# A change to a kernel

A Trainium2 kernel in Tile. Each change is traced through the code before it is run; then its result is given, and at the end why.

## The inputs

From the reference program:

~~~python
D_MODEL = 1024
BATCH = 1
SEQ = 256
DEPTH = 2
HEAD_DIM = 64
GROUP_HEADS = 4
GROUP_WIDTH = GROUP_HEADS * HEAD_DIM
N_GROUPS = 4
D_MIX = N_GROUPS * GROUP_WIDTH
NSA_HEADS = GROUP_HEADS
GDN_HEADS = GROUP_HEADS
MLSTM_HEADS = GROUP_HEADS
CMP_STRIDE = 16
CMP_BLOCK = 2 * CMP_STRIDE
CMP_HIDDEN = 256
SLC_BLOCK = 64
N_SLC = 16
N_LOCAL_SLC = 2
WINDOW = 512
Q_BLOCK = 128
FORCE = 1e6
N_BUCKETS = 32
MAX_DISTANCE = 128
SC_WIDTH = 3
GDN_CONV = 4
GDN_CHUNK = 64
MLSTM_CHUNK = 64
D_FF = 2816
N_SUBLAYERS = 3
EPS = 1e-6
D_IN = sum(s for _, s in IN_LAYOUT)
N_META = 16
N_EVEN = (DEPTH + 1) // 2
N_ODD = DEPTH // 2
LRU_WIDTH = D_MODEL // 2
LRU_HEADS = 4
LRU_HEAD_DIM = LRU_WIDTH // LRU_HEADS
CONV_WIDTH = 4
LRU_C = 8.0
MLA_HEADS = 8
MLA_NOPE = 64
MLA_ROPE = 32
MLA_V = 64
MLA_Q_RANK = D_MODEL // 4
MLA_KV_RANK = D_MODEL // 8
ATTN_BLOCK = 128
EVEN_IN = 2 * LRU_WIDTH + MLA_Q_RANK + MLA_KV_RANK + MLA_ROPE
EVEN_MIX = LRU_WIDTH + MLA_HEADS * MLA_V
RET_HEADS = 4
def setup_inputs(seed=0):
    out = dict(first_inputs(seed))
    for name, value in second_inputs(seed + 1).items():
        if name != "x":
            out[name + "_2"] = value
    return out
def setup_inputs(seed=0):
    import zlib
    import numpy as np
    out = dict(_drawn_inputs(seed))
    spreads = {}
    factors = {'norm_g': 3.759,
     'b_in': 3.134,
     'q_norm_g': 8.0,
     'k_norm_g': 8.0,
     'cmp_pos': 2.871,
     'gdn_A_log': 3.621,
     'gdn_norm_g': 8.0,
     'mlstm_norm_g': 8.0,
     'mix_norm_g': 7.314,
     'ev_conv_b_2': 3.943,
     'ev_b_rg_a_2': 47.018,
     'ev_b_rg_x_2': 26.474,
     'ev_q_norm_g_2': 8.0,
     'ev_kv_norm_g_2': 8.0}
    for name, (base, spread) in spreads.items():
        noise = np.random.default_rng([zlib.crc32(name.encode()), seed]).standard_normal(out[name].shape)
        drawn = base * np.exp(spread * noise) if base else spread * noise
        out[name] = jnp.asarray(drawn.astype(out[name].dtype))
    for name, factor in factors.items():
        out[name] = (out[name] * factor).astype(out[name].dtype)
    return out
~~~

## The kernel

This version passes the check below. Parts that the changes do not touch are left out, as marked.

~~~python
import math
from contextlib import ExitStack
import numpy as np
import concourse.bass as bass
import concourse.tile as tile
from concourse import mybir
F32 = mybir.dt.float32
F32R = mybir.dt.float32r
AF = mybir.ActivationFunctionType
ALU = mybir.AluOpType
AX = mybir.AxisListType
PSUM = bass.MemoryType.PSUM
DRAM = bass.MemoryType.DRAM
P = 128
D = 1024
T = 256
KD = 8
FT = 22
EPS = 1e-6
# ... lines 20 to 30 stand in the diff
    b = w[k0 * P:k1 * P][:, cols]
    n = b.shape[1]
    return np.ascontiguousarray(b.reshape(k1 - k0, P, n).transpose(1, 0, 2)).reshape(P, -1)
def colvec(v):
    return np.ascontiguousarray(v.reshape(-1, P).T)
class Plan:
    def __init__(self):
        self.chunks = []
        self.cols = []
        self.rows = []
    def chunk(self, key, a):
        self.chunks.append((key, a))
    def col(self, key, a):
        assert a.shape[0] == P
        self.cols.append((key, a.reshape(P, -1)))
    def row(self, key, a):
        self.rows.append((key, a.reshape(-1)))
class Banks:
    def __init__(self, pool, **names):
        self.pool, self.names = pool, names
        self.at = dict.fromkeys(names, 0)
    def tile(self, shape, dtype, name, bufs=None):
        tags = self.names[name]
        tag = tags[self.at[name] % len(tags)]
        self.at[name] += 1
        return self.pool.tile(shape, dtype, name=name, tag=f"banks_{tag}", bufs=1 if tag in "xy" else 2)
# ... lines 57 to 63 stand in the diff
            self.chunk[k] = (o, n)
            o += P * n
        self.keep = ctx.enter_context(tc.tile_pool(name="keep", bufs=1))
        self.wp = ctx.enter_context(tc.tile_pool(name="wp", bufs=1))
        self.pp = ctx.enter_context(tc.tile_pool(name="pp", bufs=1, space=PSUM))
        self.ones = self.keep.tile([P, P], F32, name="ones")
        nc.vector.memset(self.ones, 1.0)
        self.eps = {}
        for e in (EPS, EPS2):
            c = self.keep.tile([P, 1], F32, name=f"eps{len(self.eps)}")
# ... lines 74 to 86 stand in the diff
            o += c
        self.rows_ap, self.row_at, o = rows_ap, {}, 0
        for k, c in rows:
            self.row_at[k] = (o, c)
            o += c
    def col(self, k, i=None, n=1):
        o, c = self.col_at[k]
        return self.cols[:, o:o + c] if i is None else self.cols[:, o + i:o + i + n]
    def load_rows(self, pool, first, last):
        o = self.row_at[first][0]
        n = sum(self.row_at[last]) - o
        self.row0 = o
        self.rows = pool.tile([P, n], F32, name="rows")
        self.nc.sync.dma_start(self.rows, bass.AP(tensor=self.rows_ap.tensor, offset=self.rows_ap.offset + o,
                                                  ap=[[0, P], [1, n]]))
    def row(self, k):
        o, c = self.row_at[k]
        return self.rows[:, o - self.row0:o - self.row0 + c]
    def raw(self, key, pool, name, bufs):
        o, n = self.chunk[key]
        t = pool.tile([P, n], F32, name=name, bufs=bufs)
        with self.tc.issue_after(self.last(mybir.EngineType.SP)) if self.in_order else ExitStack():
            self.nc.sync.dma_start(t, bass.AP(tensor=self.stream.tensor, offset=self.stream.offset + o,
                                              ap=[[n, P], [1, n]]))
        return t
    def last(self, engine):
        return next(i for i in reversed(self.nc.cur_bb.bb.instructions) if i.engine == engine)
    def split(self, src, hi, lo, pool=False):
        self.nc.scalar.activation(hi, src, AF.Copy)
        (self.nc.gpsimd if pool else self.nc.vector).tensor_tensor(lo, src, hi.bitcast(F32), op=ALU.subtract)
    def weights(self, key, pool=False, raw=None):
        n = self.chunk[key][1]
        if raw is None:
            raw = self.raw(key, self.wp, "wraw", WRAW)
        hi = self.wp.tile([P, n], F32R, name="whi", bufs=4)
        lo = self.wp.tile([P, n], F32R, name="wlo", bufs=4)
        self.split(raw, hi, lo, pool)
        return hi, lo
    def mm(self, ps, w, x, kw, start, stop):
        wh, wl = w
        xh, xl = x
        nc = self.nc
        nc.tensor.matmul(ps, wh[:, kw], xh, start=start, stop=False)
# ... lines 130 to 145 stand in the diff
        self.mod.update(zip(rows, ts))
        for m in range(8):
            for t, (l, j) in zip(ts, rows):
                w = self.raw(f"ada{l}_{j}_{m}", pool, name, bufs)
                if piecewise and j % 3 == 0:
                    nc.gpsimd.tensor_tensor(w, w, self.cond, op=ALU.mult)
                    nc.scalar.activation(w, w, AF.Copy, accum_out=t[:, m:m + 1])
                else:
                    with ExitStack() if piecewise else self.tc.issue_after(self.last(mybir.EngineType.DVE)):
                        nc.vector.scalar_tensor_tensor(w, w, 1.0, self.cond, op0=ALU.mult, op1=ALU.mult,
                                                       accum_out=t[:, m:m + 1])
                if piecewise or m == 7:
                    n = slice(m, m + 1) if piecewise else slice(0, 8)
                    o = self.col_at[f"adab{l}"][0] + 8 * j
                    c, b = t[:, n], self.cols[:, o:o + 8][:, n]
                    s, kind = divmod(j, 3)
                    if kind == 1:
                        g = self.col(f"g{l}_{s}")
                        if m == 0 or not piecewise:
                            bg = pool.tile([P, 8], F32, name="bg", bufs=2)
                            nc.vector.scalar_tensor_tensor(bg, self.cols[:, o:o + 8], 1.0, g, op0=ALU.add, op1=ALU.mult)
                        if piecewise:
                            nc.vector.scalar_tensor_tensor(c, c, g[:, n], bg[:, n], op0=ALU.mult, op1=ALU.add)
                        else:
                            nc.vector.tensor_tensor(c, c, g, op=ALU.mult)
                            nc.vector.tensor_tensor(c, c, bg, op=ALU.add)
                    else:
                        nc.vector.tensor_tensor(c, c, b, op=ALU.add)
# ... lines 174 to 179 stand in the diff
        nc.scalar.activation(s, self.x[m], AF.Square)
        if m == 0:
            self.sqa = s
        elif m < 7:
            nc.gpsimd.tensor_tensor(self.sqa, self.sqa, s, op=ALU.add)
        else:
            self.sq7 = s
    def sum_squares(self, st):
        self.nc.tensor.matmul(st, self.ones, self.sqa, start=True, stop=False)
        self.nc.tensor.matmul(st, self.ones, self.sq7, start=False, stop=True)
        with self.ln_exp():
            self.rstd = self.rstd_of(st, T, 1.0 / D, EPS)
    def scaled(self, m, l, s):
# ... lines 193 to 199 stand in the diff
                                       op0=ALU.mult, op1=ALU.subtract)
    def shift(self, m, l, s):
        hi, lo = self.early
        self.split(self.mod[l, 3 * s][:, m:m + 1].to_broadcast([P, 2]), hi[:, m, T:], lo[:, m, T:])
    def early_products(self, ws, ps, st, at=3):
        n = ps[0].shape[-1]
        for k in range(KD):
            for w, p in zip(ws, ps):
                self.mm(p, w, [a[:, 0:n] for a in self.u[k]], slice(k * P, (k + 1) * P), k == 0, k == KD - 1)
            if k == at:
                self.sum_squares(st)
    def product(self, ps, w, x, width=P):
        for k in range(KD):
            self.mm(ps, w, x[k], slice(k * width, (k + 1) * width), k == 0, k == KD - 1)
        return ps
    def ln_exp(self):
        if self.foreign:
# ... lines 217 to 220 left out
    def rstd_of(self, ps, n, scale, eps, name="rstd"):
        nc = self.nc
        r = self.work.tile([P, n], F32, name=name, bufs=1)
        nc.scalar.activation(r, ps, AF.Ln, bias=self.eps[eps], scale=scale)
        nc.scalar.activation(r, r, AF.Exp, scale=-0.5)
        return r
    def open1(self, ctx):
        self.keep1 = ctx.enter_context(self.tc.tile_pool(name="keep1", bufs=1))
        self.work = ctx.enter_context(self.tc.tile_pool(name="work1", bufs=2))
        self.early = [a[:, :, 0:T + 2] for a in (self.vhi, self.vlo)]
        self.u = [tuple(a[:, k] for a in self.early) for k in range(KD)]
    def constants1(self, cst_ap, where):
        nc = self.nc
        t = self.keep1.tile([P, cst_ap.shape[1]], F32, name="cst")
        nc.sync.dma_start(t, cst_ap)
        self.cst = {k: t[:, o:o + w] for k, (o, w) in where.items()}
    def norm(self):
        nc, hp = self.nc, self.hp
        A, Bc = self.mod[self.l, 4], self.mod[self.l, 3]
        self.h = []
        for k in range(KD):
            t = self.work.tile([P, T], F32, name="nt", bufs=3)
            nc.vector.scalar_tensor_tensor(t, self.x[k], A[:, k:k + 1], self.rstd, op0=ALU.mult, op1=ALU.mult)
            hi = hp.tile([P, T], F32R, name=f"hhi{k}")
            lo = hp.tile([P, T], F32R, name=f"hlo{k}")
            nc.scalar.activation(hi, t, AF.Identity, bias=Bc[:, k:k + 1])
            nc.vector.scalar_tensor_tensor(lo, t, Bc[:, k:k + 1], hi.bitcast(F32), op0=ALU.add, op1=ALU.subtract)
# ... lines 248 to 266 stand in the diff
        if following:
            self.scaled(m, *following)
# ... lines 269 to 287 stand in the diff
            def gated(m, t, b):
                self.foreign = nc.scalar.activation(t[0], t[0], AF.Silu, bias=b[0])
# ... lines 290 to 374 stand in the diff
        nc.gpsimd.memset(tab, NEG)
        nc.sync.dma_start(tab[0:32, :], t5_ap)
        onehot = sb.tile([33, 384], F32, name="onehot")
# ... lines 378 to 384 stand in the diff
        nc = self.nc
        self.bt = self.keep1.tile([P, 4, T], F32, name="bt")
        self.bc = self.keep1.tile([P, 2, 4, 16], F32, name="bc")
        d = dr.tile([P, 4, 384], F32, name="bdram")
        nc.sync.dma_start(d, self.bv)
        nc.sync.dma_start(self.bt, bass.AP(tensor=d.tensor, offset=d.offset + 127, ap=[[1535, P], [384, 4], [1, T]]))
# ... lines 391 to 395 left out
    def mixer(self, l, ada_jobs=()):
        nc, tc = self.nc, self.tc
        psum = Banks(self.pp, pa="b", pc="c", acc="xy", pd="d")
        with tc.tile_pool(name=f"mx{l}", bufs=1) as mx, tc.tile_pool(name=f"mh{l}", bufs=1) as hp:
# ... lines 400 to 403 left out
            for a, n in ((1, "pa"), (0, "acc"), (2, "acc")):
                ps = self.early_ps[a] = [psum.tile([P, T + 2], F32, name=n, bufs=2) for _ in range(2)]
                keys = [f"wc_{l}_{2 * a + f}" for f in range(2)]
                if a == 1:
                    self.early_products([self.weights(k, True) for k in keys], ps, psum.tile([P, T], F32, name="pc"))
# ... lines 409 to 418 left out
    def weave(self, streams):
        live = [[start, pace, g, None] for g, start, pace in streams]
        while live:
            s = min((s for s in live if s[3] is None or s[3] in self.ready), key=lambda s: s[0])
            at = s[0]
# ... lines 424 to 433 left out
    def outputs(self):
# ... lines 435 to 440 left out
        def products(ks, ms):
            for k in ks:
                if k not in ahead:
                    ahead[k] = self.weights(f"wo_{l}_{k}")
            for m in ms:
                for k in ks:
                    self.mm(acc[m // 2][:, m % 2], ahead[k], self.y[k], slice(m * P, (m + 1) * P),
                            k == OUT_ORDER[0] and m % 2 == 0, k == OUT_ORDER[-1] and m % 2 == 1)
        acc = [bank("acc") for _ in range(2)]
# ... lines 450 to 496 left out
        ps = self.proj(f"wa_{l}_3", True)
# ... lines 498 to 508 left out
        ps = [self.psum.tile([P, 384], F32, name="acc", bufs=2) for _ in range(2)]
# ... lines 510 to 545 left out
        ps = [self.psum.tile([P, 512], F32, name="acc", bufs=2) for _ in range(2)]
# ... lines 547 to 581 left out
        ps = self.early_ps[3]
# ... lines 583 to 587 left out
        ps = self.psum.tile([P, 2, 28], F32, name="pc", bufs=2)
# ... lines 589 to 599 left out
        ps = self.psum.tile([P, T], F32, name="acc", bufs=2)
        return self.product(ps, self.weights(key, pool), self.h)
    def proj_tok(self, keys, ps, pool=False):
# ... lines 603 to 662 left out
        ps = big([P, 2, 2, 8])
# ... lines 664 to 687 left out
        ps = big([P, 2, T])
# ... lines 689 to 713 left out
        bg = self.t([P, 2, 4], "cbg")
# ... lines 715 to 726 left out
        nc.vector.tensor_tensor(kbg, psk, self.heads_b(bg), op=ALU.mult)
# ... lines 728 to 732 left out
        wide = [self.c2([P, 2, 4, 64], f"cwide{a}") for a in range(2)]
# ... lines 734 to 753 left out
        ps = big([P, 2, 4, 64])
# ... lines 755 to 860 left out
        ps = big([P, 2, 2, 64])
# ... lines 862 to 881 left out
        ps = big(bb)
# ... lines 883 to 894 left out
        ps = big([P, 2, 4, 4])
# ... lines 896 to 931 left out
        ps = big(bb)
# ... lines 933 to 935 left out
        nc.vector.tensor_tensor(wt, ps, r4, op=ALU.add)
        nc.scalar.activation(wt, wt, AF.Exp)
        ps = big(bb)
# ... lines 939 to 945 left out
        nc.vector.tensor_tensor(sT, ps, wt, op=ALU.mult)
        yield
        ps = big(bb)
# ... lines 949 to 1001 left out
    def compress(self):
# ... lines 1003 to 1017 left out
        for b in range(2):
# ... lines 1019 to 1036 left out
            if b == 0:
# ... lines 1038 to 1041 left out
                ks = self.t([P, 16], "akcs")
# ... lines 1043 to 1060 left out
    def nsa(self):
# ... lines 1062 to 1084 left out
        keys = {(0, 0): kn[0:64], (0, 1): kx[64:128], (1, 0): kx[0:64], (1, 1): kn[64:128]}
# ... lines 1086 to 1107 left out
        for t in range(2):
# ... lines 1109 to 1118 left out
            for b in range(2):
                pt = None
                for hh in range(4):
# ... lines 1122 to 1128 left out
                    nc.scalar.activation(p[:, 0:n], p[:, 0:n], AF.Exp, bias=nmx[:, b, t, hh:hh + 1], scale=-1.0,
                                         accum_out=sm[:, 1 + b, t, hh:hh + 1])
# ... lines 1131 to 1156 left out
        ps = big([P, 2, T])
# ... lines 1158 to 1170 left out
    def weigh(self, w, sums, t, b):
        nc = self.nc
        nc.vector.tensor_scalar(w, sums, 1e-30, None, op0=ALU.max)
        nc.vector.reciprocal(w, w)
        nc.vector.tensor_tensor(w, w, self.sig[:, t, b:12:3], op=ALU.mult)
    def short_conv(self):
        nc, l = self.nc, self.l
        big = self.bank("acc")
# ... lines 1179 to 1181 left out
        ps = big([P, T])
        for f in range(2):
            nc.tensor.matmul(ps, self.ones, sq[:, f], start=f == 0, stop=f == 1)
        r = self.d2([P, T], "br")
        nc.scalar.activation(r, ps, AF.Ln, bias=self.eps[EPS], scale=1.0 / 256)
        nc.scalar.activation(r, r, AF.Exp, scale=-0.5)
# ... lines 1188 to 1194 stand in the diff
OUT_ORDER = (2, 3, 6, 7, 0, 1, 4, 5)
IN_LAYOUT = (
    ("a_q", 256), ("a_k_cmp", 64), ("a_v_cmp", 64), ("a_k_slc", 64), ("a_v_slc", 64), ("a_k_win", 64), ("a_v_win", 64),
    ("a_gate", 12), ("b_b", 256), ("b_c", 256), ("b_x", 256), ("c_q", 256), ("c_k", 256), ("c_v", 256),
# ... lines 1199 to 1201 left out
def in_cols(*parts):
    at, o = {}, 0
    for n, w in IN_LAYOUT:
        at[n] = (o, w)
        o += w
    out = []
    for p in parts:
        if isinstance(p, str):
            o, w = at[p]
# ... lines 1211 to 1223 left out
def plan_mixer(pl, inp, l):
# ... lines 1225 to 1232 left out
    for k in range(0, KD, 2):
        pl.chunk(f"wta_{l}_{k}", blocks(w, k, k + 2, AV_COLS + in_cols("d_v")))
    for b, kv in enumerate("kv"):
        w1, w2 = inp[f"cmp_{kv}_w1"][l], inp[f"cmp_{kv}_w2"][l]
        for r in range(0, 16, 4):
            pl.chunk(f"w1_{l}_{b}_{r}", blocks(w1, r, r + 4, slice(None)))
        pl.chunk(f"w2c_{l}_{b}", blocks(np.concatenate([w2, w2], 1) if b == 0 else w2, 0, 2, slice(None)))
# ... lines 1240 to 1243 left out
    for k in range(0, KD, 2):
        pl.chunk(f"wtb_{l}_{k}", blocks(w, k, k + 2, in_cols("c_z", "d_o")))
    for f in range(2):
        for z in (1, 2, 0):
            put(f"wb_{l}_{f}_{z}", F_TILES[14 + 3 * f + z])
    for k in OUT_ORDER:
# ... lines 1250 to 1255 stand in the diff
def plan_ffn(pl, inp, l, s):
# ... lines 1257 to 1263 stand in the diff
    for m in range(KD):
# ... lines 1265 to 1270 stand in the diff
            pl.col(f"g{l}_{s}", colvec(inp["norm_g"][l, s]))
        b = inp["b_in"][l]
        pl.col(f"bF{l}", np.stack([b[c] for c in F_TILES], 1))
        pl.col(f"qg{l}", np.tile(inp["q_norm_g"][l], 2)[:, None])
        pl.col(f"kg{l}", np.tile(inp["k_norm_g"][l], 2)[:, None])
        pl.col(f"pos{l}", colvec(inp["cmp_pos"][l].reshape(-1)))
        pl.col(f"gcw{l}", inp["gdn_conv_w"][l].reshape(4, 6, P).transpose(2, 1, 0))
        pl.col(f"scw{l}", inp["sc_conv_w"][l].reshape(3, 2, P).transpose(2, 1, 0))
        pl.col(f"mixg{l}", inp["mix_norm_g"][l].reshape(4, P).T)
        pl.row(f"bsc{l}", b[SC_COLS])
        pl.row(f"bsc2_{l}", np.concatenate([inp["gdn_dt_bias"][l], inp["mlstm_f_bias"][l]]))
# ... lines 1282 to 1293 left out
def constants():
# ... lines 1295 to 1327 left out
    t5 = np.ascontiguousarray(oh[0:33], np.float32)
    return pack(c) + (t5,)
TN = 272
TOK = ((0, 128), (128, 256), (256, 272))
EVEN_ORDER = "g0 k0 q0 q1 g1 K a0 c0 a1 a2 c1 q2 a3 c2 r1 r2 q3 a4 a5 c3 r0 g2 a6 r3 g3 F a7".split()
EVEN_POOL = (7, 8, 9, 10, 11)
BUFS = {"acc": 4, "tr": 2}
ALPHA = 4.0 ** 0.25
MLA_SCALE = 96.0 ** -0.5
EVEN_BANKS = dict(acc="bby", out="bbydd")
class Block2(Block1):
    def open2(self, ctx, cst_ap, where):
        nc, tc = self.nc, self.tc
        keep = ctx.enter_context(tc.tile_pool(name="keep2", bufs=1))
        self.work = ctx.enter_context(tc.tile_pool(name="work2", bufs=2))
        self.v = [(self.vhi[:, k], self.vlo[:, k]) for k in range(KD)]
# ... lines 1344 to 1357 stand in the diff
        nc = self.nc
        n = self.z[m].shape[1]
        z, g = self.z[m], self.ln[0][:, m:m + 1]
        nc.vector.tensor_tensor(z, z, self.provisional, op=ALU.subtract)
        if m == 0 and self.v:
            gb = [c[:, :, None] for c in self.ln]
            for i in range(2):
                self.split(gb[i], self.vhi[:, :, n + i:n + i + 1], self.vlo[:, :, n + i:n + i + 1])
        if self.v:
            hi, lo = self.v[m]
            nc.scalar.activation(hi[:, 0:n], z, AF.Copy, scale=g)
            nc.vector.scalar_tensor_tensor(lo[:, 0:n], z, g, hi[:, 0:n].bitcast(F32), op0=ALU.mult, op1=ALU.subtract)
# ... lines 1370 to 1380 left out
        elif m in (5, 6):
# ... lines 1382 to 1401 left out
    def moments(self, tile):
        nc = self.nc
        n = self.z[0].shape[1]
        ps = [tile([P, n]) for _ in range(2)]
# ... lines 1406 to 1409 left out
        self.mean, self.rstd = (w.tile([P, n], F32, name=k, bufs=1) for k in ("mean2", "rstd"))
        v = w.tile([P, n], F32, name="var", bufs=1)
        nc.scalar.activation(v, ps[1], AF.Square, scale=1.0 / D)
        nc.scalar.activation(self.mean, ps[1], AF.Copy, scale=1.0 / D)
# ... lines 1414 to 1417 left out
    def normed_z(self, hp=None):
        nc = self.nc
        g, b = self.ln
        mean, rstd = self.mean, self.rstd
# ... lines 1422 to 1433 left out
    def ahead(self, psum, key, o, moments=None):
        nc = self.nc
        n = self.z[0].shape[1]
        ps = psum.tile([P, n - o + 2], F32, name="acc", bufs=4)
# ... lines 1438 to 1447 left out
    def dense(self, psum, key, x, n, pool=False, name="acc"):
        ps = psum.tile([P, n], F32, name=name)
# ... lines 1450 to 1455 left out
    def mlp(self, l, n, out_ap=None):
        nc, tc = self.nc, self.tc
        psum = Banks(self.pp, acc="dc", st="b", tr="xy")
        with tc.tile_pool(name=f"qg{l}", bufs=1) as gp:
            g = []
            pair = lambda shape: psum.tile(shape, F32, name="st", bufs=2)
            for m in range(32):
                a, shift = self.ahead(psum, f"m1_{l}_{m}", 0, pair if m == 0 else None)
                if m == 0:
                    steps = self.normed_z()
# ... lines 1466 to 1468 left out
                hi = gp.tile([P, n], F32R, name=f"ghi{m}")
                lo = gp.tile([P, n], F32R, name=f"glo{m}")
# ... lines 1471 to 1485 left out
    def even(self, hp, h):
        nc, tc, c = self.nc, self.tc, self.cst
        psum = Banks(self.pp, o="x", s="c", t="d", **EVEN_BANKS)
        with tc.tile_pool(name="ex", bufs=1) as ex:
            def t(shape, name, bufs=1):
                return ex.tile(shape, F32, name=name, bufs=bufs)
            def acc(shape):
                return psum.tile(shape, F32, name="acc")
# ... lines 1494 to 1498 left out
            for first, n, g in ((0, 2, "qng"), (2, 1, "kvng")):
# ... lines 1500 to 1510 left out
                for j in range(n):
                    nc.vector.scalar_tensor_tensor(v[:, j], v[:, j], self.col(g, j), r, op0=ALU.mult, op1=ALU.mult)
                    hi = ex.tile([P, TN], F32R, name=f"lhi{first + j}")
# ... lines 1514 to 1679 left out
    def odd(self, hk, cst_ap, where):
        nc, tc = self.nc, self.tc
        psum = Banks(self.pp, acc="bbxy", b="dc")
        with tc.tile_pool(name="ox", bufs=1) as ox:
# ... lines 1684 to 1787 left out
    def store(self, pieces, psum, sb, out_ap):
        nc = self.nc
        ps = psum.tile([P, 2, 2], F32, name="st")
        sums = ((self.sq, self.sq7), (self.sd, self.z[7]))
        ones = self.ones[:, 0:1]
# ... lines 1793 to 1815 left out
def plan_even(pl, inp):
# ... lines 1817 to 1827 left out
    def query(q):
        uq = inp["ev_w_uq_2"][0]
        parts = []
# ... lines 1831 to 1887 left out
    return np.arange(TN, dtype=np.float32)[:, None] * inv.astype(np.float32)[None, :]
def pack(c):
    where, o, parts = {}, 0, []
    for k, a in c.items():
        a = np.asarray(a, np.float32).reshape(P, -1)
        where[k] = (o, a.shape[1])
# ... lines 1894 to 1906 left out
def constants3():
# ... lines 1908 to 1910 left out
    for hd in range(4):
        lg = math.log(1.0 - 2.0 ** (-5.0 - hd))
        for i, (t0, t1) in enumerate(TOK):
            q0 = max(0, t0 - 16)
            d = (np.arange(q0, T) + 16)[None, :] - np.arange(t0, t0 + P)[:, None]
            c[f"dec{i}_{hd}"] = np.where(d >= 0, np.exp(lg * np.maximum(d, 0)), 0.0) / 16.0
    return pack(c)
def second(b, cst2, where2, cst3, where3, out_ap):
    nc, tc = b.nc, b.tc
    with ExitStack() as ctx:
        b.open2(ctx, cst2, where2)
        hk = ctx.enter_context(tc.tile_pool(name="hk", bufs=1))
        with tc.tile_pool(name="yk", bufs=1) as yk:
            b.even(yk, b.h)
# ... lines 1925 to 1959 stand in the diff
    plan_cols2(pl, inp)
    for l in range(2):
        for j in range(9):
# ... lines 1963 to 1971 left out
def kernel(**inputs):
    import concourse.bacc as bacc
    from concourse.bass_utils import run_bass_kernel_spmd
    inp = {k: np.asarray(v) for k, v in inputs.items()}
    pl = plan_all(inp)
    cst1, where1, onehot = constants()
# ... lines 1978 to 1980 left out
    stream = np.empty(sum(P * n for _, n in sizes), np.float32)
    o = 0
    for _, a in pl.chunks:
        stream[o:o + a.size] = a.reshape(-1)
        o += a.size
    arrays = {
# ... lines 1987 to 1995 stand in the diff
    }
    nc = bacc.Bacc("TRN2", target_bir_lowering=False, num_devices=1)
    ap = {k: nc.dram_tensor(f"in_{k}_dram", a.shape, F32, kind="ExternalInput").ap() for k, a in arrays.items()}
    out = nc.dram_tensor("out_0_dram", (T, D), F32, kind="ExternalOutput").ap()
# ... lines 2000 to 2006 stand in the diff
~~~

## The check

Each version is built for the chip and then run in the instruction-level simulator with its race detector on. The run must end, and the outputs must be finite and agree with the reference within bounds. A version can fail by a data race, a semaphore race, a deadlock, NaN or inf, wrong values, a read of memory that it has not written, or a refusal by the build. The simulator fills memory that was never written with NaN and refuses most reads of bytes that still belong to an earlier tile. Tile gives a tile its slot at its first write; tiles of one tag take their slots in the order in which the code first writes them, while other ready work may be reordered; a deadlock over slots is found when the kernel is built. The race detector takes semaphore waits and drains, with what follows from them, as order. Queue order serves between TensorE's matmuls and transposes, except in the row-tile case below; on another engine it does not order a compute instruction's write after an earlier compute instruction's read, whatever the distance. It also counts as data races, when nothing orders them, two engines on one PSUM bank and 32-partition quadrant, reads included; two matmuls from different row tiles of one tiling mode into one bank and quadrant; and two Pool instructions in which different Q7 cores both read or both write the same 16 partitions, the cores being counted from each operand's start partition. A wait on an engine's compute instruction covers its earlier compute instructions. Most reads of SBUF or PSUM bytes last written under another tensor's name are refused, padding included.

## Change 1, to the kernel above

~~~diff
--- before.py
+++ after.py
@@ -20,11 +20,10 @@
 EPS2 = 1e-5
 NEG = -1e30
 WRAW = 4
-FIRST = 6
-LO0, LO1 = 8, 20
-CALLS = list(range(FIRST, 3 * FIRST))
-SHIFTS = (1, 3, 4, 6, 8, 8)
+WIDE = 6
+FIRST = 8
 PLACES = 16
+ADA0 = 8
 SIDE = 12
 W2_CUTS = ((0, 8), (8, 15), (15, 22))
 def blocks(w, k0, k1, cols):
@@ -57,7 +56,7 @@
 class Core:
     def __init__(self, nc, tc, ctx, stream, sizes, cols_ap, cols, rows_ap, rows, ident_ap):
         self.nc, self.tc = nc, tc
-        self.in_order = False
+        self.in_order = self.in_parts = False
         self.stream, self.chunk, o = stream, {}, 0
         for k, n in sizes:
             assert k not in self.chunk
@@ -74,13 +73,13 @@
             nc.vector.memset(c, e)
             self.eps[e] = c
         self.ident = self.keep.tile([P, P], F32, name="ident")
-        nc.sync.dma_start(self.ident, ident_ap)
+        self.ident_ap = ident_ap
         self.z = [self.keep.tile([P, TN], F32, name=f"z{m}") for m in range(KD)]
         self.x = [z[:, TN - T:] for z in self.z]
         self.vhi, self.vlo = (self.keep.tile([P, KD, TN + 2], F32R, name=n) for n in ("vhi", "vlo"))
         n = sum(c for _, c in cols)
         self.cols = self.keep.tile([P, n], F32, name="cols")
-        nc.sync.dma_start(self.cols, cols_ap)
+        self.cols_ap = cols_ap
         self.col_at, o = {}, 0
         for k, c in cols:
             self.col_at[k] = (o, c)
@@ -130,16 +129,15 @@
         nc.tensor.matmul(ps, wh[:, kw], xl, start=False, stop=False)
         nc.tensor.matmul(ps, wl[:, kw], xh, start=False, stop=stop)
 class Block1(Core):
-    def condition(self, c_ap, psum, pool):
+    def in_turn(self, tile, ap):
+        with self.tc.issue_after(self.last(mybir.EngineType.SP)):
+            self.nc.sync.dma_start(tile, ap)
+    def condition(self, c_ap):
         nc = self.nc
         self.mod = {}
-        c = pool.tile([1, D], F32, name="crow", tag="g", bufs=PLACES)
-        nc.sync.dma_start(c, c_ap)
         self.cond = self.keep1.tile([P, D], F32, name="cond")
-        for n in (slice(0, 512), slice(512, D)):
-            ps = psum.tile([P, 512], F32, name="acc2", bufs=3)
-            nc.tensor.matmul(ps, self.ones[0:1, :], c[:, n], start=True, stop=True)
-            self.foreign = nc.scalar.activation(self.cond[:, n], ps, AF.Silu)
+        nc.sync.dma_start(self.cond, bass.AP(tensor=c_ap.tensor, offset=c_ap.offset, ap=[[0, P], [1, D]]))
+        self.foreign = nc.scalar.activation(self.cond, self.cond, AF.Silu)
     def ada(self, pool, rows, name="wada", bufs=2, piecewise=False):
         nc = self.nc
         ts = [self.keep1.tile([P, 8], F32, name=f"mod{l}_{j}") for l, j in rows]
@@ -174,6 +172,39 @@
                         if kind == 2 and s != 1:
                             nc.vector.tensor_scalar(c, c, 0.5, None, op0=ALU.mult)
                 yield
+    def ada_parts(self, pool, rows, name="wada", bufs=3):
+        nc = self.nc
+        for l, j in rows:
+            t = self.mod[l, j] = self.keep1.tile([P, 8], F32, name=f"mod{l}_{j}")
+            o = self.col_at[f"adab{l}"][0] + 8 * j
+            s, kind = divmod(j, 3)
+            for m in range(8):
+                w = self.raw(f"ada{l}_{j}_{m}", pool, name, bufs)
+                c, b = t[:, m:m + 1], self.cols[:, o + m:o + m + 1]
+                nc.vector.scalar_tensor_tensor(w, w, 1.0, self.cond, op0=ALU.mult, op1=ALU.mult, accum_out=c)
+                if kind == 1:
+                    g = self.col(f"g{l}_{s}")
+                    if m == 0:
+                        bg = pool.tile([P, 8], F32, name="bg", bufs=2)
+                        nc.vector.scalar_tensor_tensor(bg, self.cols[:, o:o + 8], 1.0, g, op0=ALU.add, op1=ALU.mult)
+                    nc.vector.scalar_tensor_tensor(c, c, g[:, m:m + 1], bg[:, m:m + 1], op0=ALU.mult, op1=ALU.add)
+                elif kind == 2 and s != 1:
+                    nc.vector.tensor_scalar(c, c, b, 0.5, op0=ALU.add, op1=ALU.mult)
+                else:
+                    nc.vector.tensor_tensor(c, c, b, op=ALU.add)
+                yield
+    def strips(self, ps, stat, parts, ks=range(KD)):
+        for k in ks:
+            j = 32 * (k % 4)
+            self.nc.tensor.matmul(ps[j:j + 32], stat[:, k:k + 1].to_broadcast([P, 32]), parts[k], start=k < 4, stop=k >= 4)
+    def columns(self, ps, psum, pool):
+        nc = self.nc
+        a = pool.tile([P, 512], F32, name="strips", bufs=2)
+        nc.scalar.activation(a, ps, AF.Copy)
+        out = psum.tile([P, 4], F32, name="st")
+        for i in range(4):
+            nc.tensor.matmul(out[:, i:i + 1], a[:, i * P:(i + 1) * P], self.col("strip"), start=True, stop=True)
+        return out
     def squares(self, m):
         nc = self.nc
         s = self.work.tile([P, T], F32, name="sqt" if m else "sqa", bufs=2 if m else 1)
@@ -193,7 +224,7 @@
         nc = self.nc
         hi, lo = self.early
         A = self.mod[l, 3 * s + 1]
-        if (l, 3 * s) in self.mod:
+        if (l, 3 * s) in self.mod and not self.in_parts:
             self.shift(m, l, s)
         nc.scalar.activation(hi[:, m, 0:T], self.x[m], AF.Copy, scale=A[:, m:m + 1])
         nc.vector.scalar_tensor_tensor(lo[:, m, 0:T], self.x[m], A[:, m:m + 1], hi[:, m, 0:T].bitcast(F32),
@@ -248,19 +279,6 @@
             self.h.append((hi, lo))
             yield
         self.ready.add("h")
-    def load_x(self, x_ap, psum, pool):
-        nc = self.nc
-        tok = []
-        for t in range(2):
-            a = pool.tile([P, D], F32, name="xtok", bufs=2)
-            nc.sync.dma_start(a, x_ap[t * P:(t + 1) * P, :])
-            tok.append(a)
-        for m in range(KD):
-            ps = psum.tile([P, T], F32, name="acc2", bufs=3)
-            for t in range(2):
-                nc.tensor.transpose(ps[:, t * P:(t + 1) * P], tok[t][:, m * P:(m + 1) * P], self.ident)
-            nc.scalar.activation(self.x[m], ps, AF.Copy)
-            self.squares(m)
     def add_out(self, m, ps, gate, following):
         self.nc.vector.scalar_tensor_tensor(self.x[m], ps, gate[:, m:m + 1], self.x[m],
                                             op0=ALU.mult, op1=ALU.add)
@@ -269,19 +287,19 @@
             self.squares(m)
         else:
             self.split(self.z[m], *self.h[m])
-    def ffn(self, l, s, ada1, ada2, start=None, side=None):
+    def ffn(self, l, s, ada1, ada2, begin=None, side=None):
         nc, tc = self.nc, self.tc
-        psum = Banks(self.pp, acc="bbccdd", st="xy", acc2="ddy")
+        psum = Banks(self.pp, acc="bbccdd", st="xy", acc2="ddy", late="dd")
         with tc.tile_pool(name=f"fh{l}_{s}", bufs=1) as hp:
             keys = lambda m: [f"w13_{l}_{s}_{m}_{z}" for z in range(2)]
             acc = lambda n=T + 2: [psum.tile([P, n], F32, name="acc") for _ in range(2)]
             st = lambda: psum.tile([P, T], F32, name="st")
             g, places = [None] * FT, [None] * (FT // 2)
-            m0 = 0
+            m0, late, steps = 0, [], None
             def scaled(ps):
                 t = []
                 for z in range(2):
-                    a = hp.tile([P, T], F32, name="se", bufs=2 * FIRST + 4 if start else 4)
+                    a = hp.tile([P, T], F32, name="se", bufs=4)
                     nc.vector.tensor_tensor(a, ps[z][:, 0:T], self.rstd, op=ALU.mult)
                     t.append(a)
                 return t
@@ -290,85 +308,69 @@
                 d = hp.tile([P, T], F32, name="sb", bufs=2)
                 nc.vector.scalar_tensor_tensor(d, t[1], b[1], t[0], op0=ALU.add, op1=ALU.mult)
                 if places[m // 2] is None:
-                    places[m // 2] = hp.tile([P, 4, T], F32R, name="g", bufs=PLACES if start else FT // 2)
+                    places[m // 2] = hp.tile([P, 4, T], F32R, name="g", bufs=PLACES if begin else FT // 2)
                 g[m] = [places[m // 2][:, 2 * (m % 2) + i] for i in range(2)]
                 self.split(d, *g[m], True)
-            if start:
+            if begin:
                 m0 = FIRST
                 self.in_order = True
-                raws, shifts = start(psum, hp)
-                held = []
-                n = 0
-                for m in range(m0):
-                    ps = acc(T)
-                    ws = [self.weights(k, m == 0, r) for k, r in zip(keys(m), raws)]
-                    if m == 0:
-                        self.early_products(ws, ps, st())
-                    else:
-                        for z in range(2):
-                            self.product(ps[z], ws[z], [(a[:, 0:T], b[:, 0:T]) for a, b in self.u])
-                    held.append((raws, scaled(ps)))
-                    if m + 1 < m0:
-                        raws = [self.raw(k, hp, "g", PLACES) for k in keys(m + 1)]
-                    for k in range(n, SHIFTS[m]):
-                        next(shifts)
-                        self.shift(k, l, s)
-                    n = SHIFTS[m]
-                self.in_order = False
-                loaded = self.last(mybir.EngineType.SP)
-            steps = self.ada(hp, ada1)
+                late = begin(psum, hp)
+                self.in_parts = True
+                steps = self.ada_parts(hp, ada1 + ada2)
+            else:
+                steps = self.ada(hp, ada1)
             for m in range(m0, FT):
-                with tc.issue_after(loaded) if start and m < m0 + 2 else ExitStack():
-                    ps = acc()
-                    if m == 0:
-                        self.early_products([self.weights(k, True) for k in keys(0)], ps, st())
-                    else:
-                        for z in range(2):
-                            self.product(ps[z], self.weights(keys(m)[z], z == 1 and (m % 2 == 1 or start and LO0 <= m < LO1)), self.u)
+                ps = acc()
+                if m == 0:
+                    self.early_products([self.weights(k, True) for k in keys(0)], ps, st())
+                else:
+                    for z in range(2):
+                        self.product(ps[z], self.weights(keys(m)[z], z == 1 and m % 2 == 1), self.u)
                 b = hp.tile([P, 2], F32, name="sh", bufs=4)
                 t = scaled(ps)
                 for z in range(2):
-                    nc.vector.tensor_copy(b[:, z:z + 1], ps[z][:, T:T + 1])
+                    if begin:
+                        nc.scalar.activation(b[:, z:z + 1], ps[z][:, T:T + 1], AF.Copy)
+                    else:
+                        nc.vector.tensor_copy(b[:, z:z + 1], ps[z][:, T:T + 1])
                 gated(m, t, [b[:, z:z + 1] for z in range(2)])
-                if start and m in CALLS:
-                    i, z = divmod(CALLS.index(m), 2)
-                    raws, t = held[i]
-                    c = psum.tile([P, P], F32, name="st")
-                    nc.tensor.transpose(c, self.shifted(raws[z], self.mod[l, 3 * s], hp), self.ident)
-                    if z == 0:
-                        late = hp.tile([P, 2], F32, name="late", bufs=2)
-                    nc.scalar.activation(c, c, AF.Copy, accum_out=late[:, z:z + 1])
-                    if z == 1:
-                        gated(i, t, [late[:, z:z + 1] for z in range(2)])
+                if late:
+                    gated(*late.pop(0))
                 if m == SIDE and side:
                     with tc.issue_after(self.last(mybir.EngineType.SP)):
                         side(psum, hp)
-                a = 8 * len(ada1)
-                with tc.issue_after(loaded) if start and m < m0 + 3 else ExitStack():
+                if begin:
+                    if m >= ADA0:
+                        next(steps)
+                else:
+                    a = 8 * len(ada1)
                     for _ in range((m + 1 - m0) * a // (FT - m0) - (m - m0) * a // (FT - m0)):
                         next(steps)
-            for _ in steps:
-                pass
-            steps = self.ada(hp, ada2)
+            self.in_order = False
+            if not begin:
+                for _ in steps:
+                    pass
+                steps = self.ada(hp, ada2)
             self.h = [(a[:, 0:TN], b[:, 0:TN]) for a, b in zip(*([v[:, k] for k in range(KD)] for v in (self.vhi, self.vlo)))]
             for m in range(KD):
                 ps = psum.tile([P, T], F32, name="acc2", bufs=3)
-                for _ in ada2:
-                    next(steps)
+                if begin:
+                    for _ in range(min(2, 8 * len(ada1 + ada2) - (FT - ADA0) - 2 * m)):
+                        next(steps)
+                else:
+                    for _ in ada2:
+                        next(steps)
                 for k0, k1 in W2_CUTS:
                     w = self.weights(f"w2_{l}_{s}_{m}_{k0}")
                     for k in range(k0, k1):
                         self.mm(ps, w, g[k], slice((k - k0) * P, (k - k0 + 1) * P), k == 0, k == FT - 1)
                 self.add_out(m, ps, self.mod[l, 3 * s + 2], (l, 1) if s == 0 else (1, 0) if l == 0 else None)
+                if begin and m == 5:
+                    hi, lo = self.early
+                    self.split(self.mod[l, 3][:, :, None].to_broadcast([P, KD, 2]), hi[:, :, T:], lo[:, :, T:])
             for _ in steps:
                 pass
-    def shifted(self, w, shift, pool):
-        nc = self.nc
-        e = pool.tile([P, P], F32, name="shifted", bufs=2)
-        nc.vector.tensor_scalar(e, w[:, 0:P], shift[:, 0:1], None, op0=ALU.mult)
-        for k in range(1, KD):
-            nc.vector.scalar_tensor_tensor(e, w[:, k * P:(k + 1) * P], shift[:, k:k + 1], e, op0=ALU.mult, op1=ALU.add)
-        return e
+            self.in_parts = False
     def bias_tables(self, t5_ap, onehot_ap, psum, sb):
         nc = self.nc
         tab = sb.tile([33, 4], F32, name="tab")
@@ -378,7 +380,7 @@
         nc.sync.dma_start(onehot, onehot_ap)
         v = self.bv = sb.tile([P, 4, 384], F32, name="bv")
         for h in range(4):
-            ps = psum.tile([P, 384], F32, name="acc2", bufs=3)
+            ps = psum.tile([P, 384], F32, name="st")
             nc.tensor.matmul(ps, tab[:, h:h + 1].to_broadcast([33, P]), onehot, start=True, stop=True)
             nc.scalar.activation(v[:, h, :], ps, AF.Copy)
     def skew(self, dr):
@@ -1188,7 +1190,7 @@
         for f in range(2):
             nc.vector.scalar_tensor_tensor(yb[:, f], yb[:, f], self.col(f"mixg{l}", 2 + f), r, op0=ALU.mult, op1=ALU.mult)
             self.split(yb[:, f], *self.y_tile(2 + f))
-PACE = [{"gdn": (3.1, 0.64), "mlstm": (30.0, 1.5), "nsa": (30.0, 0.71), "norm": (0.5, 0.2), "ada": (30.0, 1.5),
+PACE = [{"gdn": (3.1, 0.64), "mlstm": (30.0, 1.5), "nsa": (30.0, 0.71), "norm": (0.5, 0.2), "ada": (8.0, 1.7),
          "out": (0.0, 2.0), "conv": (0.0, 1.0)},
         {"gdn": (4.0, 0.7), "mlstm": (28.6, 1.23), "nsa": (30.0, 0.53), "norm": (0.5, 0.3), "ada": (30.0, 1.5),
          "out": (5.0, 0.5), "conv": (0.0, 1.0)}]
@@ -1250,6 +1252,11 @@
         pl.chunk(f"wo_{l}_{k}", blocks(inp["w_out"][l], k, k + 1, slice(None)))
 def plan_ada(pl, inp, l, j):
     w = inp["ada_w"][l]
+    if l == j == 0:
+        for h in range(2):
+            for q in range(0, KD, 2):
+                pl.chunk(f"ada0_0_{h}_{q}", blocks(w, q, q + 2, slice(512 * h, 512 * (h + 1))))
+        return
     for m in range(8):
         o = j * D + m * P
         pl.chunk(f"ada{l}_{j}_{m}", np.ascontiguousarray(w[:, o:o + P].T))
@@ -1257,7 +1264,14 @@
     w13 = inp["ffn1_w13" if s == 0 else "ffn2_w13"][l]
     w2 = inp["ffn1_w2" if s == 0 else "ffn2_w2"][l]
     F = FT * P
-    for m in range(FT):
+    m0 = 0
+    if l == s == 0:
+        m0 = WIDE
+        o = [z * F + m * P for m in range(WIDE) for z in range(2)]
+        a = np.concatenate([blocks(w13, k, k + 1, slice(i, i + P)) for k in range(KD) for i in o], 1)
+        for i in range(len(o)):
+            pl.chunk(f"w13_wide_{i}", a[:, i * D:(i + 1) * D])
+    for m in range(m0, FT):
         for z in range(2):
             o = z * F + m * P
             pl.chunk(f"w13_{l}_{s}_{m}_{z}", blocks(w13, 0, KD, slice(o, o + P)))
@@ -1265,6 +1279,8 @@
         for k0, k1 in W2_CUTS:
             pl.chunk(f"w2_{l}_{s}_{m}_{k0}", blocks(w2, k0, k1, slice(m * P, (m + 1) * P)))
 def plan_cols1(pl, inp):
+    pl.col("c", colvec(inp["c"][0]))
+    pl.col("strip", (np.arange(P) % 32 == 0).astype(np.float32)[:, None])
     for l in range(2):
         pl.col(f"adab{l}", colvec(inp["ada_b"][l]))
         for s in range(3):
@@ -1344,14 +1360,6 @@
         t = keep.tile([P, cst_ap.shape[1]], F32, name="cst2")
         nc.sync.dma_start(t, cst_ap)
         self.cst = {k: t[:, o:o + w] for k, (o, w) in where.items()}
-    def load_meta(self, meta_ap, psum, pool):
-        nc = self.nc
-        a = pool.tile([16, D], F32, name="meta", tag="xtok", bufs=2)
-        nc.sync.dma_start(a, meta_ap)
-        for m in range(KD):
-            ps = psum.tile([P, 16], F32, name="acc2", bufs=3)
-            nc.tensor.transpose(ps, a[:, m * P:(m + 1) * P], self.ident[0:16, 0:16])
-            nc.vector.tensor_copy(self.z[m][:, 0:16], ps)
     def h_tiles(self, hp, k, n):
         return (hp.tile([P, n], F32R, name=f"hhi{k}"), hp.tile([P, n], F32R, name=f"hlo{k}"))
     def center(self, m):
@@ -1925,35 +1933,114 @@
         b.mlp(0, TN)
         b.odd(hk, cst3, where3)
         b.mlp(1, T, out_ap)
-def first(b, x_ap, c_ap, meta_ap, t5_ap, onehot_ap, cst_ap, where):
-    tc = b.tc
+def first(b, z_ap, c_ap, t5_ap, onehot_ap, cst_ap, where):
+    nc, tc = b.nc, b.tc
     with ExitStack() as ctx:
         b.open1(ctx)
         dr = ctx.enter_context(tc.tile_pool(name="bd", bufs=1, space=DRAM))
-        def start(psum, pool):
-            b.condition(c_ap, psum, pool)
-            b.load_x(x_ap, psum, pool)
+        def begin(psum, pool):
+            b.condition(c_ap)
+            steps = b.ada_parts(pool, [(0, 1)])
+            acc = [psum.tile([P, 2, T], F32, name="acc") for _ in range(WIDE)]
+            n = 2 * WIDE
+            raws, ws = [], []
+            load_z = lambda k: b.in_turn(b.z[k], z_ap[k])
+            def wide():
+                raws.append(b.raw(f"w13_wide_{len(raws)}", pool, "g", PLACES))
+                ws.append(b.weights(f"w13_wide_{len(raws) - 1}", False, raws[-1]))
+            def products(k, f0, f1):
+                for f in range(f0, f1):
+                    i, j = divmod(k * n + f, 8)
+                    b.mm(acc[f // 2][:, f % 2], ws[i], [a[:, 0:T] for a in b.u[k]], slice(j * P, (j + 1) * P),
+                         k == 0 and f % 2 == 0, k == KD - 1 and f % 2 == 1)
+            def feature(k):
+                if k == 0:
+                    b.in_turn(b.cols, b.cols_ap)
+                next(steps)
+                load_z(k)
+                b.scaled(k, 0, 0)
+                b.squares(k)
+            cond = pool.tile([P, KD], F32, name="condc")
+            shift = b.keep1.tile([P, 8], F32, name="mod0_0")
+            o = b.col_at["adab0"][0]
+            sums = [None, None]
+            def shift_part(h, q):
+                if q == 0:
+                    sums[h] = psum.tile([P, 512], F32, name="st")
+                w = b.raw(f"ada0_0_{h}_{2 * q}", pool, "wada", 3)
+                a = [w[:, k % 2 * 512:(k % 2 + 1) * 512] for k in range(KD)]
+                b.strips(sums[h], cond, a, range(2 * q, 2 * q + 2))
+            def finish(h):
+                c = b.columns(sums[h], psum, pool)
+                n = slice(4 * h, 4 * h + 4)
+                nc.vector.tensor_tensor(shift[:, n], c, b.cols[:, o:o + 8][:, n], op=ALU.add)
+                hi, lo = b.early
+                b.split(shift[:, n, None].to_broadcast([P, 4, 2]), hi[:, n, T:], lo[:, n, T:])
+            feature(0)
+            b.foreign = nc.scalar.activation(cond, b.col("c"), AF.Silu)
+            wide()
+            for k in range(KD):
+                if k + 1 < KD:
+                    feature(k + 1)
+                while 8 * len(ws) < n * (k + 1):
+                    wide()
+                if k == 6:
+                    b.sum_squares(psum.tile([P, T], F32, name="st"))
+                products(k, 0, n)
+                if k >= 4:
+                    shift_part(0, k - 4)
+            held = []
+            for m in range(WIDE):
+                t = pool.tile([P, 2, T], F32, name="se2", bufs=FIRST)
+                nc.vector.tensor_tensor(t, acc[m], b.rstd[:, None, :].to_broadcast([P, 2, T]), op=ALU.mult)
+                held.append(t)
+            finish(0)
+            q = 0
+            for m in range(WIDE, FIRST):
+                t = pool.tile([P, 2, T], F32, name="se2", bufs=FIRST)
+                for z in range(2):
+                    raws.append(b.raw(f"w13_0_0_{m}_{z}", pool, "g", PLACES))
+                    ps = psum.tile([P, T], F32, name="acc")
+                    b.product(ps, b.weights(f"w13_0_0_{m}_{z}", False, raws[-1]), [(a[:, 0:T], c[:, 0:T]) for a, c in b.u])
+                    nc.vector.tensor_tensor(t[:, z], ps, b.rstd, op=ALU.mult)
+                    shift_part(1, q)
+                    q += 1
+                held.append(t)
+            parts = [[raws[(12 * k + 4 * i) // 8][:, (12 * k + 4 * i) % 8 * P:][:, 0:512] for k in range(KD)] for i in range(3)]
+            late = pool.tile([P, 4, 4], F32, name="late")
+            def taken(i, ps):
+                nc.vector.tensor_copy(late[:, i], b.columns(ps, psum, pool))
+            ps = [psum.tile([P, 512], F32, name="late") for _ in range(2)]
+            for i in range(2):
+                b.strips(ps[i], shift, parts[i], range(4))
+            finish(1)
+            for i in range(2):
+                b.strips(ps[i], shift, parts[i], range(4, KD))
+            for i in range(2):
+                taken(i, ps[i])
+            ps = [psum.tile([P, 512], F32, name="late") for _ in range(2)]
+            b.strips(ps[0], shift, parts[2])
+            for i in range(4):
+                a = raws[12 + i]
+                b.strips(ps[1][:, i * P:(i + 1) * P], shift, [a[:, k * P:(k + 1) * P] for k in range(KD)])
+            for i in range(2):
+                taken(2 + i, ps[i])
+            psum.at["acc"] += 2
+            c = lambda m, z: late[:, m // 2, 2 * (m % 2) + z:2 * (m % 2) + z + 1]
+            return [(m, [held[m][:, z] for z in range(2)], [c(m, z) for z in range(2)]) for m in range(FIRST)]
+        def side(psum, pool):
+            nc.sync.dma_start(b.ident, b.ident_ap)
+            b.constants1(cst_ap, where)
             b.bias_tables(t5_ap, onehot_ap, psum, pool)
-            steps = b.ada(pool, [(0, 1)], "g", PLACES, True)
-            raws = []
-            for m in range(KD):
-                next(steps)
-                b.scaled(m, 0, 0)
-                if m in (3, 5):
-                    raws.append(b.raw(f"w13_0_0_0_{len(raws)}", pool, "g", PLACES))
-            return raws, b.ada(pool, [(0, 0)], "g", PLACES, True)
-        def side(psum, pool):
-            b.load_meta(meta_ap, psum, pool)
-            b.constants1(cst_ap, where)
             b.skew(dr)
         for l in range(2):
             a = iter(ADA_JOBS[5 * l:])
-            b.ffn(l, 0, next(a), next(a), *((start, side) if l == 0 else ()))
+            b.ffn(l, 0, next(a), next(a), *((begin, side) if l == 0 else ()))
             b.mixer(l, next(a))
             b.ffn(l, 2, next(a), next(a))
 ROWS = [(l, j) for l in range(2) for j in range(9)]
-ADA = (2, 5, 7, 8, 11, 12, 15, 17, 17, 18, 18)
-ADA_JOBS = [ROWS[a:b] for a, b in zip(ADA, ADA[1:])]
+ADA = (2, 5, 5, 8, 11, 12, 15, 17, 17, 18, 18)
+ADA_JOBS = [[(0, 4), (0, 2), (0, 3)]] + [ROWS[a:b] for a, b in zip(ADA[1:], ADA[2:])]
 def plan_all(inp):
     pl = Plan()
     plan_cols1(pl, inp)
@@ -1987,9 +2074,8 @@
         "stream": stream,
         "cols": np.ascontiguousarray(np.concatenate([a for _, a in pl.cols], 1)),
         "rows": np.concatenate([a for _, a in pl.rows]),
-        "x": np.ascontiguousarray(inp["x"][0]),
+        "z": np.ascontiguousarray(np.concatenate([inp["meta_tokens_2"], inp["x"][0]]).T.reshape(KD, P, TN)),
         "c": np.ascontiguousarray(inp["c"]),
-        "meta": np.ascontiguousarray(inp["meta_tokens_2"]),
         "t5": np.ascontiguousarray(inp["t5_table"]),
         "onehot": onehot, "cst1": cst1, "cst2": cst2, "cst3": cst3,
         "ident": np.eye(P, dtype=np.float32),
@@ -2000,7 +2086,7 @@
     with tile.TileContext(nc, schedule_with_timeline_sim=True) as tc, ExitStack() as ctx:
         b = Block2(nc, tc, ctx, ap["stream"], sizes, ap["cols"], [(k, a.shape[1]) for k, a in pl.cols],
                    ap["rows"], [(k, a.size) for k, a in pl.rows], ap["ident"])
-        first(b, ap["x"], ap["c"], ap["meta"], ap["t5"], ap["onehot"], ap["cst1"], where1)
+        first(b, ap["z"], ap["c"], ap["t5"], ap["onehot"], ap["cst1"], where1)
         second(b, ap["cst2"], where2, ap["cst3"], where3, out)
     r = run_bass_kernel_spmd(nc, [{f"in_{k}_dram": a for k, a in arrays.items()}], core_ids=[0])
     return r.results[0]["out_0_dram"].reshape(1, T, D)
~~~

### Trace

**Step 1. The hunks.**
- Constants: `WIDE = 6`, `FIRST = 8`, `ADA0 = 8`; `CALLS` and `SHIFTS` go.
- `Core`: the DMAs into `ident` and `cols` leave `__init__`; `in_parts` is new.
- `condition` becomes a broadcast DMA plus in-place Silu.
- New `ada_parts`, `strips`, `columns`; `scaled` skips `shift` under `in_parts`.
- `load_x`, `load_meta`, `shifted` go; `z` arrives already transposed.
- `ffn`: `begin` replaces `start`; bank list `late="dd"`; `se` has 4 buffers; the order of ada steps changes.
- `bias_tables` uses `st`; PACE for layer 0's `ada` changes.
- Plans: `ada0_0_{h}_{q}`, `w13_wide_{i}`, columns `c` and `strip`.
- `first`: `begin`, `side`, a new `ADA_JOBS`; arrays `z` for `x` and `meta`.

**Step 2. Who writes `cols` and `ident` before they are read?** `feature(0)` runs `b.in_turn(b.cols, b.cols_ap)` before `next(steps)`, and `cond` reads `b.col("c")` after that. `condition` reads no column. `in_turn` needs an earlier SP instruction; `condition` has issued one. `ident` is loaded in `side` at m = 12; the transposes that used it earlier are gone from `begin` and the main loop. Both close.

**Step 3. Input layout.** `z` is [272, 1024] transposed to [8, 128, 272]; `z_ap[k]` fills the whole of `b.z[k]`. Columns 0 to 15 are meta and `x` is `z[:, 16:]`, matching the deleted loaders. The condition DMA repeats only its source, which the Trainium skill's DMA page allows.

**Step 4. Wide chunks.** `a` holds 8 × 12 blocks of 128 columns, so 12 chunks of 1024. Block k·12 + f lies in chunk (12k+f)//8 at place (12k+f)%8, as `products` reads it. k = 0 needs chunks 0 and 1; `while 8 * len(ws) < n * (k + 1)` gives 2. k = 1 gives 3, k = 2 gives 5 (40 ≥ 36), k = 7 gives 12. `whi` has 4 slots; the fifth waits for chunk 0, read by `products(0)`, traced earlier. No cycle.

**Step 5. Two groups in one bank.** `acc` is [P, 2, 256] fp32, exactly 2 KiB. Only f even at k = 0 has `start`; f odd writes disjoint columns without it. The Trainium skill's PSUM page gives this idiom: first_mm only on the first matmul in the bank. Could the odd half go first? An even/odd pair sits in the same chunk and uses the same `u[k]`, and both halves write one bank of one tile, so Tile keeps their matmuls in code order on TensorE's queue and the even goes first.

**Step 6. `strips`.** k = 0..3 write partitions 0, 32, 64, 96 with `start`; k = 4..7 add there. M = 32 clears only its own quadrant, and the contraction covers all 128 rows, so no two row tiles meet. In each strip all 32 rows are equal; column `strip` is 1 at rows 0, 32, 64, 96. `columns` thus gives out[m, i] = the sum of four rows, which is the full product. Its four N = 1 matmuls with `start` clear bits, not data, and none accumulates. For `ps[1]` of the last pair, group i finishes all eight k before group i+1 clears the bits: the groups write one bank of one tile, so Tile keeps their matmuls in code order. ACT reads 128 partitions × 512 columns, all written.

**Step 7. Late terms.** `parts[i]` at k starts at block 12k+4i, a multiple of 4, so 512 columns stay within a chunk. It covers m = 2i and 2i+1; `late[:, m//2, 2*(m%2)+z]` agrees. `raws[12..15]` are m = 6 and 7. `strips(..., range(4))` reads `shift` columns 0..3, written by `finish(0)`; columns 4..7 are read after `finish(1)`.

**Step 8. Bank order.** `acc` takes b b c c d d, then b b c c for m = 6, 7. `late` takes d d d d; `at["acc"] += 2` puts m = 8 on b. `st`: sums[0] x, squares y, `finish(0)` x, sums[1] y, `finish(1)` x, then y x y x. `finish(0)`'s output needs x, held by its own input; `activation(a, ps)` frees it before the matmul that reads `a`. In the later turns the bank is freed by a read traced earlier. No slot cycle appears.

**Step 9. `g` slots.** 12 + 4 raw tiles fill 16 places. The first `places` tile, m = 8, waits for `raws[0]`, whose last readers are the strips traced in `begin`. `late` holds 8 entries, popped at m = 8..15. `se2` has 8 buffers for 8 tiles.

**Step 10. Squares and rstd.** `sum_squares` is called at k = 6, after `feature(7)` made `sq7`. `finish` writes columns T.. of `early` for every k before m = 8 reads width T+2.

**Step 11. Ada counts.** Three rows give 24 steps: m = 8..21 takes 14, then `min(2, 10 - 2m)` gives 2 for W2 m = 0..4 and none after. At W2 m = 0, 16 are done, so (0,4) and gate (0,2) are complete before `add_out`. (0,3) ends at m = 4; the split to columns T: follows m = 5. Those columns' earlier readers are matmuls of the same tile, which the framework orders.

**Step 12. Rows moved to the mixer.** Job 2 is now (0,5), (0,6), (0,7) instead of (0,7) alone; the list still has ten. `self.mod` gets its keys at the generator's first step, now at 8.0 rather than 30. Is gate (0,5) looked up sooner? `outputs` starts at 0.0 and its gate line is left out, so this stays open. `add_out` uses the gate where it uses (0,7), which is made by that same generator.

**Step 13. Forced DMA order.** With `in_order` on, each raw follows the last SP instruction. `wada` (3 slots) is released by DVE or by strips traced earlier. After `side`, raws follow `skew`'s load, which needs the store of `bv` into `d`, and through it `tab`, `onehot`, four matmuls and ACT copies; none of these needs a later raw.

**Step 14. Space.** Removed: 12 `se` (12 KiB), `xtok` (8), `shifted` (1). Added: `se2` (16), `strips` (4), a third `wada` (4). Growth is about 3 KiB. The width of `cst` and the remaining tags are left out, so no total can be formed; this risk remains.

**Step 15. Operands.** `columns` and the bias copies read PSUM on ACT; Pool gets no PSUM operand. `rstd[:, None, :]` broadcasts a free dimension; `held` takes one PSUM input per DVE instruction. All are legal.

**Step 16. Weighing.** No printed line yields a fault. The riskiest new access is the quadrant-wise accumulation in `strips`, closed by `start=k < 4` with `j = 32 * (k % 4)`. What remains is space and the unseen gate lookup. The forecast is a pass.

Verdict before the run: it passes the check (chance of passing: 72 in 100).

### Result

The version passed the check. It also gave the right result on a Trainium2 chip.

## Why change 1 passed

A near version read memory that it had not written, or went out of bounds:

~~~text
RuntimeError: Attempt to read data for sbuf tensor cols_81 (id: 20) accessed memory that's uninitialized
~~~

From that version to this one:

~~~diff
--- before.py
+++ after.py
@@ -1955,7 +1955,7 @@
                          k == 0 and f % 2 == 0, k == KD - 1 and f % 2 == 1)
             def feature(k):
-                next(steps)
                 if k == 0:
                     b.in_turn(b.cols, b.cols_ap)
+                next(steps)
                 load_z(k)
                 b.scaled(k, 0, 0)
~~~

The easiest break was the moved load of `cols`. It used to be issued in `__init__`; now it is issued inside `feature(0)`, beside the generator that reads the tile. `ada_parts(pool, [(0, 1)])` runs nothing until its first `next(steps)`. That step has `kind == 1` and `m == 0`, so it computes `bg` from `self.cols[:, o:o + 8]` and `g`, then uses `bg` and `g` for `c`.

The line that keeps this right is `b.in_turn(b.cols, b.cols_ap)` standing before `next(steps)`. Dependencies follow the order in which the code issues accesses, so the read waits for the DMA.

The near version only swaps these two. The read of `cols` is then issued first, with no earlier write to wait for, and the later DMA can only be ordered behind it. Its message says that `cols_81` "accessed memory that's uninitialized". The message names the tensor but not the instruction; the `bg` computation is the likely reader.

The rule comes from the check, which refuses a read of unwritten memory, and the message confirms it. What the near version does on a chip was not run.

The trace in hindsight. The forecast was right. Step 2 decided it: it put the `cols` load before `next(steps)` and before `b.col("c")`. It did not name the `bg` read inside the generator, which is the first reader.



The slot, chunk, step and space counts in steps 4, 8, 9, 11 and 14 come out the same on recounting.

Step 5 rested on the code order between the even and odd halves, which Tile keeps for matmuls into one bank of one tile. Step 12 rested on the left-out gate line, and step 14 on a total that could not be formed. The passing build settles the space doubt and the gate lookup, and the correct values agree with the order.

To carry over. When a load moves out of a constructor to a later point, find the first consumer, including reads inside a generator that run only at its first `next`, and check that the load is issued before it.
